# A change to a kernel

A Trainium2 kernel in Tile. Each change is traced through the code before it is run; then its result is given, and at the end why.

## The inputs

From the reference program:

~~~python
D_MODEL = 1024
BATCH = 1
SEQ = 512
DEPTH = 2
EPS = 1e-6
ROPE_THETA = 500000.0
Q_BLOCK = 128
D_FF = 2816
NEG_BIG = -1e30
FORCE_SCORE = 1e9
A_HEADS = 6
A_Q_RANK = 192
A_KV_RANK = 128
A_NOPE = 64
A_ROPE = 32
A_V = 64
B_HEADS = 6
B_KV_GROUPS = 2
B_HPG = B_HEADS // B_KV_GROUPS
B_DH = 64
B_ROT = B_DH // 4
CMP_LEN = 32
CMP_STRIDE = 16
SLC_LEN = 64
SLC_TOPN = 16
WINDOW = 512
C_HEADS = 4
C_DH = 32
C_ROT = C_DH // 4
MIX_WIDTH = A_HEADS * A_V + B_HEADS * B_DH + C_HEADS * 2 * C_DH
A_COLS = A_Q_RANK + A_KV_RANK + A_ROPE
B_COLS = B_HEADS * B_DH + 6 * B_KV_GROUPS * B_DH + 3 * B_HEADS
C_COLS = 3 * C_HEADS * 2 * C_DH
IN_COLS = A_COLS + B_COLS + C_COLS
kernel_name = 'hybrid_mla_nsa_diffattn_macaron'
~~~

The reference program's inputs, by name, type and shape:

~~~text
x: float32 [1, 512, 1024]
positions: int32 [1, 512]
ffn1_norm: float32 [2, 1024]
ffn1_wg: float32 [2, 1024, 2816]
ffn1_wu: float32 [2, 1024, 2816]
ffn1_wd: float32 [2, 2816, 1024]
mix_norm: float32 [2, 1024]
w_in: float32 [2, 1024, 2290]
mla_q_norm: float32 [2, 192]
mla_kv_norm: float32 [2, 128]
mla_w_uq: float32 [2, 192, 576]
mla_w_ukv: float32 [2, 128, 768]
nsa_pe_k: float32 [2, 32, 64]
nsa_pe_v: float32 [2, 32, 64]
nsa_phi_k1: float32 [2, 2048, 64]
nsa_phi_k2: float32 [2, 64, 64]
nsa_phi_v1: float32 [2, 2048, 64]
nsa_phi_v2: float32 [2, 64, 64]
diff_lq1: float32 [2, 32]
diff_lk1: float32 [2, 32]
diff_lq2: float32 [2, 32]
diff_lk2: float32 [2, 32]
diff_sub_norm: float32 [2, 64]
w_out: float32 [2, 1024, 1024]
ffn2_norm: float32 [2, 1024]
ffn2_wg: float32 [2, 1024, 2816]
ffn2_wu: float32 [2, 1024, 2816]
ffn2_wd: float32 [2, 2816, 1024]
final_norm: float32 [1024]
~~~

## The kernel

This version passes the check below.

~~~python
import math
from itertools import islice
from contextlib import ExitStack
import concourse.bass as bass
import concourse.tile as tile
from concourse import mybir
from concourse._compat import with_exitstack
F32 = mybir.dt.float32
F32R = mybir.dt.float32r
BF16 = mybir.dt.bfloat16
I32 = mybir.dt.int32
AF = mybir.ActivationFunctionType
ALU = mybir.AluOpType
AX = mybir.AxisListType
P = 128
T = 512
NT = T // P
D = 1024
KD = D // P
DFF = 2816
KF = DFF // P
L = 2
EPS = 1e-6
NB = 17
WPAD = 2 * (T + 32)
A_SCALE = 96.0 ** -0.5
B_SCALE = 64.0 ** -0.5
C_SCALE = 32.0 ** -0.5
INV_A = [float.fromhex(v) for v in (
    "0x1.0000000000000p+0", "0x1.c2ef780000000p-2", "0x1.8d27600000000p-3", "0x1.5dc95a0000000p-4",
    "0x1.3411900000000p-5", "0x1.0f53860000000p-6", "0x1.ddee9e0000000p-8", "0x1.a4ee400000000p-9",
    "0x1.72ba420000000p-10", "0x1.46831a0000000p-11", "0x1.1f91f00000000p-12", "0x1.fa8b860000000p-14",
    "0x1.be21880000000p-15", "0x1.88ec200000000p-16", "0x1.5a0f4e0000000p-17", "0x1.30c94e0000000p-18")]
INV_B = [float.fromhex(v) for v in (
    "0x1.0000000000000p+0", "0x1.8d27600000000p-3", "0x1.3411900000000p-5", "0x1.ddee9e0000000p-8",
    "0x1.72ba420000000p-10", "0x1.1f91f00000000p-12", "0x1.be21880000000p-15", "0x1.5a0f4e0000000p-17")]
INV_C = [float.fromhex(v) for v in (
    "0x1.0000000000000p+0", "0x1.3411900000000p-5", "0x1.72ba420000000p-10", "0x1.be21880000000p-15")]
T_POS = [(0, 0), (1, 0), (2, 0), (1, 384)]
C_ID, C_ONE, C_BLK, C_MSK, C_CM, C_C01, C_FRQ, C_SGN, C_END = 0, 128, 256, 384, 512, 640, 768, 771, 774
@with_exitstack
def tile_hybrid_trunk(ctx: ExitStack, tc: tile.TileContext, I, out, dbg=None):
    nc = tc.nc
    pe, ve, sc, gp, sy = nc.tensor, nc.vector, nc.scalar, nc.gpsimd, nc.sync
    cp = ctx.enter_context(tc.tile_pool(name="cp", bufs=1))
    wp = ctx.enter_context(tc.tile_pool(name="wp", bufs=1))
    bp = ctx.enter_context(tc.tile_pool(name="bp", bufs=1))
    tp = ctx.enter_context(tc.tile_pool(name="tp", bufs=1))
    sp = ctx.enter_context(tc.tile_pool(name="sp", bufs=1))
    pp = ctx.enter_context(tc.tile_pool(name="pp", bufs=1, space=bass.MemoryType.PSUM))
    dp = ctx.enter_context(tc.tile_pool(name="dp", bufs=1, space=bass.MemoryType.DRAM))
    uid = [0]
    def nm(s):
        uid[0] += 1
        return f"{s}_{uid[0]}"
    BANKS = {"m": 3, "s": 2, "t": 2, "o": 1}
    ALL = "mstmstmo"
    turn = [0]
    def psum(tags, shape=(P, T)):
        turn[0] += 1
        tag = tags[turn[0] % len(tags)]
        return pp.tile(list(shape), F32, tag=tag, name=nm("ps" + tag), bufs=BANKS[tag])
    def btile(dt=F32R, shape=(P, 2, T)):
        return bp.tile(list(shape), dt, tag="b", name=nm("b"), bufs=NB)
    PAIRS = {"qk": 8, "pt": 4}
    def pair(tag, dt=F32R):
        return bp.tile([P, 2, T], dt, tag=tag, name=nm(tag), bufs=PAIRS[tag])
    def tmp(dt=F32, shape=(P, T)):
        return tp.tile(list(shape), dt, tag="t", name=nm("t"), bufs=6)
    def wide():
        return tp.tile([P, 1280], F32, tag="pn", name=nm("pn"), bufs=4)
    def two():
        w = wide()
        return w[:, 0:T], w[:, T:2 * T]
    def loaded(src):
        t = tp.tile([P, T], F32, tag="xin", name=nm("xin"), bufs=2)
        sy.dma_start(t, src)
        return t
    def small(shape, tag, dt=F32, bufs=2):
        return sp.tile(list(shape), dt, tag=tag, name=nm(tag), bufs=bufs)
    def f32(ap):
        return ap.bitcast(F32) if ap.dtype == F32R else ap
    def split(src, hi, lo, scale=None, eng=ve):
        if scale is None:
            sc.copy(hi, src)
            return eng.tensor_tensor(lo, src, f32(hi), op=ALU.subtract)
        sc.mul(hi, src, scale)
        return eng.scalar_tensor_tensor(lo, src, scale, f32(hi), op0=ALU.mult, op1=ALU.subtract)
    def weights(src, rows=P, cols=8 * P, eng=gp):
        raw = wp.tile([P, 8 * P], F32, tag="raw", name=nm("raw"), bufs=2)
        sy.dma_start(raw[:rows, :cols], src)
        hl = wp.tile([P, 2, WPAD], F32R, tag="whl", name=nm("whl"), bufs=3)
        split(raw[:rows, :cols], hl[:rows, 0, :cols], hl[:rows, 1, :cols], eng=eng)
        return hl
    def move(dst, src):
        return sy.dma_start(f32(dst), f32(src))
    PASS = ((0, 0), (0, 1), (1, 0))
    def mm3(ps, pairs, first=True, last=True):
        n = len(pairs)
        for k, (w, x) in enumerate(pairs):
            for j, (a, b) in enumerate(PASS):
                pe.matmul(ps, w(a), x(b), start=first and k == 0 and j == 0, stop=last and k == n - 1 and j == 2)
    def rsqrt(ps, mul, r):
        ms, y = tmp(), tmp()
        ve.tensor_scalar(ms, ps, mul, EPS, op0=ALU.mult, op1=ALU.add)
        sc.activation(y, ms, AF.Ln)
        sc.activation(y, y, AF.Exp, scale=-0.5)
        ve.scalar_tensor_tensor(r, y, -0.5, y, op0=ALU.mult, op1=ALU.mult)
        ve.tensor_tensor(r, r, ms, op=ALU.mult)
        ve.scalar_tensor_tensor(r, r, 1.5, y, op0=ALU.add, op1=ALU.mult)
        return r
    cst = cp.tile([P, C_END], F32, name="cst")
    sy.dma_start(cst, I["consts"])
    ident = cst[:, C_ID:C_ID + P]
    ones = cst[:, C_ONE:C_ONE + P]
    blk = cst[:, C_BLK:C_BLK + P]
    cmask = cst[:, C_CM:C_CM + P].rearrange("p (i c) -> p i c", i=NT)
    c01 = cst[:, C_C01:C_C01 + P].rearrange("p (i c) -> p i c", i=NT)
    idb = cp.tile([P, P], BF16, name="idb")
    mskb = cp.tile([P, P], BF16, name="mskb")
    gp.tensor_copy(idb, ident)
    gp.tensor_copy(mskb, cst[:, C_MSK:C_MSK + P])
    gains = cp.tile([P, 3 * L + 1, KD], F32, name="gains")
    sy.dma_start(gains, I["gains"])
    xs = [I["xT"]]
    class Normed:
        def __init__(self, gi, final=False):
            self.gi, self.final, self.hl, self.acc = gi, final, [], None
            if xs[-1] is not I["xT"] or gi:
                xs.append(dp.tile([P, KD, T], F32, name=nm("xs")))
            self.keep = xs[-1]
        def take(self, m, x):
            if self.keep is not I["xT"] and not self.final:
                sy.dma_start(self.keep[:, m], x)
            g = gains[:, self.gi, m:m + 1]
            if self.final:
                if m % 2 == 0:
                    self.pair = btile(F32)
                gp.tensor_scalar(self.pair[:, m % 2], x, g, None, op0=ALU.mult)
                self.hl.append(self.pair[:, m % 2])
            else:
                t = btile()
                split(x, t[:, 0], t[:, 1], g)
                self.hl.append(t)
            sq = tmp()
            sc.activation(sq, x, AF.Square)
            if self.acc is not None:
                gp.tensor_tensor(sq, sq, self.acc, op=ALU.add)
            self.acc = sq
            if m == KD - 1:
                self.sum = psum("o")
                pe.matmul(self.sum, ones, self.acc, start=True, stop=True)
    tabs = dp.tile([3, 2, P, T], F32, name="tabs")
    def rotary():
        pos_i = tmp(I32)
        sy.dma_start(pos_i, I["positions"].broadcast_to([P, T]))
        pos = tmp()
        ve.tensor_copy(pos, pos_i)
        c1 = 6.28125
        c2 = float.fromhex("0x1.fb4p-10")
        c3 = 2 * math.pi - c1 - c2
        for g in range(3):
            n, r = two()
            ve.tensor_scalar(r, pos, cst[:, C_FRQ + g:C_FRQ + g + 1], None, op0=ALU.mult)
            ve.tensor_scalar(n, r, 1.0 / (2 * math.pi), 12582912.0, op0=ALU.mult, op1=ALU.add)
            ve.tensor_scalar(n, n, -12582912.0, None, op0=ALU.add)
            for c in (c1, c2, c3):
                ve.scalar_tensor_tensor(r, n, -c, r, op0=ALU.mult, op1=ALU.add)
            ve.tensor_scalar(r, r, 3.1415925, -3.1415925, op0=ALU.min, op1=ALU.max)
            s, h = two()
            sc.activation(s, r, AF.Sin)
            sc.activation(h, r, AF.Sin, scale=0.5)
            ve.tensor_scalar(s, s, cst[:, C_SGN + g:C_SGN + g + 1], None, op0=ALU.mult)
            ve.tensor_tensor(h, h, h, op=ALU.mult)
            ve.tensor_scalar(h, h, -2.0, 1.0, op0=ALU.mult, op1=ALU.add)
            sy.dma_start(tabs[g, 0], h)
            sy.dma_start(tabs[g, 1], s)
    last_silu = [None]
    def ffn(l, xn, wgu, wd, nxt, hook=None):
        rs = None
        hs = []
        for f in range(KF):
            if f == 4 and hook:
                hook()
            pss = []
            for j in range(2):
                w = weights(wgu[l, f, j], eng=ve)
                pj = psum(ALL)
                mm3(pj, [((lambda a, k=k: w[:, a, k * P:(k + 1) * P]), (lambda b, k=k: xn.hl[k][:, b])) for k in range(KD)])
                pss.append(pj)
            if rs is None:
                rs = rsqrt(xn.sum, 1.0 / D, small([P, T], "rstd"))
            g, u = two()
            ve.tensor_tensor(g, pss[0], rs, op=ALU.mult)
            last_silu[0] = sc.activation(g, g, AF.Silu)
            ve.tensor_tensor(u, pss[1], rs, op=ALU.mult)
            gp.tensor_tensor(u, u, g, op=ALU.mult)
            ht = pair("qk") if f < 8 else pair("pt") if f < 12 else btile()
            split(u, ht[:, 0], ht[:, 1])
            hs.append(ht)
        for m in range(KD):
            py = psum(ALL)
            for c0 in range(0, KF, 8):
                n = min(8, KF - c0)
                w = weights(wd[l, m, :, c0 * P:(c0 + n) * P], cols=n * P, eng=ve)
                mm3(py, [((lambda a, k=k: w[:, a, k * P:(k + 1) * P]),
                          (lambda b, k=k: hs[c0 + k][:, b])) for k in range(n)],
                    first=c0 == 0, last=c0 + n == KF)
            x = loaded(xn.keep[:, m])
            xo = tmp()
            ve.scalar_tensor_tensor(xo, py, 0.5, x, op0=ALU.mult, op1=ALU.add)
            nxt.take(m, xo)
    SWAP16 = [(i + 16) % 32 for i in range(32)]
    SWAP8 = [i + 8 if i < 8 else i - 8 if i < 16 else i for i in range(32)]
    SWAP4 = [i + 4 if i < 4 else i - 4 if i < 8 else i for i in range(32)]
    def rope(src, cos, sin, swap, r0=0, r1=P):
        t, sw = tmp()[r0:r1], tmp()[r0:r1]
        ve.stream_shuffle(sw, src, swap)
        ve.tensor_tensor(t, src, cos[r0:r1], op=ALU.mult)
        gp.tensor_tensor(sw, sw, sin[r0:r1], op=ALU.mult)
        gp.tensor_tensor(t, t, sw, op=ALU.add)
        return t
    def tables(g, by):
        t = btile(F32)
        for j in range(2):
            gp.tensor_tensor(t[:, j], loaded(tabs[g, j]), by, op=ALU.mult)
        return t[:, 0], t[:, 1]
    def mm(*args, **kw):
        return tc.keep_in_program_order(pe.matmul(*args, **kw))
    def mm3y(ps, pairs):
        n = len(pairs)
        for k, (w, x) in enumerate(pairs):
            for j, (a, b) in enumerate(PASS):
                mm(ps, w(a), x(b), start=k == j == 0, stop=k == n - 1 and j == 2)
                yield
    def turn_tile(dst, src, idn):
        return tc.keep_in_program_order(pe.transpose(dst, src, idn))
    def scores(passes, out):
        w = wide()
        pn = [w[:, 0:128], w[:, 128:384], w[:, 384:768], w[:, 768:1280]]
        sm = small([P, NT], "sm", bufs=4)
        for i in range(NT):
            n = (i + 1) * P
            ps = psum("s")
            for j, (q, k) in enumerate(passes):
                mm(ps[:, :n], q[:, i * P:n], k[:, :n], start=j == 0, stop=False)
            mm(ps[:, n - P:n], idb, mskb, start=False, stop=True)
            nmx = small([P, 1], "nmx", bufs=8)
            ve.reduce_max(nmx, ps[:, :n], axis=AX.X, negate=True)
            sc.activation(pn[i], ps[:, :n], AF.Exp, bias=nmx, accum_out=sm[:, i:i + 1])
            if i == NT - 1:
                out += [pn, sm]
            yield
    def turned(pn, pt):
        for b in range(3):
            bank = psum("t")
            for j in range(NT):
                bb, c = T_POS[j]
                if bb != b:
                    continue
                for i in range(j, NT):
                    o = c + (i - j) * P
                    turn_tile(bank[:, o:o + P], pn[i][:, j * P:(j + 1) * P], ident)
            n = 2 * P if b == 2 else T
            t = pair("pt") if b < 2 else tp.tile([P, 2, 2 * P], F32R, tag="pt2", name=nm("pt2"), bufs=2)
            split(bank[:, :n], t[:, 0, :n], t[:, 1, :n])
            pt.append(t)
            yield
    def weigh(po, pt, v, first, last):
        for j in range(NT):
            b, c = T_POS[j]
            ph, pl = (pt[b][:, k, c:c + T - j * P] for k in range(2))
            mm(po[:, j * P:], v[:, j], ph, start=first and j == 0, stop=False, skip_group_check=True)
            mm(po[:64, j * P:], v[:, j, 0:64], pl, start=False, stop=last and j == NT - 1, skip_group_check=True)
            if j == 0:
                yield
        yield
    def fold(po, dst):
        sc.copy(dst, po[64:128])
        ve.tensor_tensor(dst, po[0:64], dst, op=ALU.add)
    def scale_rows(pn, f):
        for i in range(NT):
            if i < 2:
                sc.mul(pn[i], pn[i], f[:, i:i + 1])
            else:
                ve.tensor_scalar(pn[i], pn[i], f[:, i:i + 1], None, op0=ALU.mult)
    def period(front, back, items, order):
        n = sum(k for k, _ in items)
        queue = [g for _, g in items]
        done, dots = 0, 0
        def work(upto):
            nonlocal done
            while queue and done < upto:
                if next(queue[0], queue) is queue:
                    queue.pop(0)
                else:
                    done += 1
        total = order.count(".")
        for c in order:
            if c == ".":
                dots += 1
                work(n * dots / total)
            elif c == "f" and front:
                next(front, None)
            elif c == "b" and back:
                next(back, None)
        for g in (front, back):
            for _ in g or ():
                pass
        while queue:
            for _ in queue.pop(0):
                pass
    def mix(l, xn, nxt):
        xg = xn.hl
        with tc.issue_after(last_silu[0].ins):
            table_set = sc.preload_act_table_set("natural_log_exp_and_others")
        rs = []
        S = {}
        ot = [None] * 8
        def norm():
            with tc.issue_after(table_set.ins):
                rs.append(rsqrt(xn.sum, 1.0 / D, small([P, T], "rstd")))
            ps = psum("t")
            for i in range(NT):
                pe.transpose(ps[:, i * 32:(i + 1) * 32], rs[0][:32, i * P:(i + 1) * P], ident[:32, :32])
            rn = small([P, NT], "rn")
            ve.tensor_copy(rn, ps[:, :P].rearrange("p (i c) -> p i c", i=NT)[:, :, 0])
            rs.append(rn)
        def project(c, done):
            w = weights(I["w_in"][l, c])
            pj = psum("m")
            yield from mm3y(pj, [((lambda a, k=k: w[:, a, k * P:(k + 1) * P]), (lambda b, k=k: xg[k][:, b])) for k in range(KD)])
            done(pj)
        def project0(c, tags, done):
            w = weights(I["w_in"][l, c])
            pj = psum(tags)
            mm3(pj, [((lambda a, k=k: w[:, a, k * P:(k + 1) * P]), (lambda b, k=k: xg[k][:, b])) for k in range(KD)])
            if not rs:
                norm()
            done(pj)
        def scaled(pj, by):
            t = tmp()
            ve.tensor_tensor(t, pj, by, op=ALU.mult)
            return t
        def halves(t, scale=None):
            hl = btile()
            n = t.shape[0]
            split(t, hl[:n, 0], hl[:n, 1], scale)
            return hl
        def park(t):
            d = dp.tile([P] + list(t.shape[1:]), F32, name=nm("park"))
            sy.dma_start(d, f32(t))
            return d
        def values(w2, key):
            w = [weights(w2[l, p]) for p in range(2)]
            v = S[key] = [btile(shape=(P, NT, 2, P)) for _ in range(2)]
            for i in range(NT):
                if i % 2 == 0:
                    pj = psum("m")
                o = 2 * P * (i % 2)
                yield from mm3y(pj[:, o:o + 2 * P], [((lambda a, k=k: xg[k][:, a, i * P:(i + 1) * P]),
                                                      (lambda b, k=k: w[k // 4][:, b, k % 4 * 2 * P:(k % 4 + 1) * 2 * P])) for k in range(KD)])
                if i % 2:
                    for j in (i - 1, i):
                        for c in range(2):
                            src = pj[:, (j % 2 * 2 + c) * P:(j % 2 * 2 + c + 1) * P].rearrange("p (h d) -> p h d", h=2)
                            split(src, v[c][:, j, :, 0:64], v[c][:, j, :, 64:128], rs[1][:, j:j + 1])
        def gathered(po, n, s):
            if s == 0:
                S["of"] = tmp()
            fold(po, S["of"][64 * s:64 * s + 64])
            if s == 1:
                ot[n] = halves(S["of"])
        def c_init():
            S["tab"] = tables(2, rs[0])
            dl = small([P, 4, 32], "dl", bufs=1)
            sy.dma_start(dl, I["diff_l"][l:l + 1].broadcast_to([P, 4, 32]))
            dn = S["dn"] = small([P, 1], "dn")
            sy.dma_start(dn, I["sub_norm"][l])
            lam0 = 0.8 - 0.6 * math.exp(-0.3 * l)
            ve.tensor_tensor(dl[:, 0:2], dl[:, 0:2], dl[:, 2:4], op=ALU.mult)
            le = small([P, 2], "le")
            ve.reduce_sum(le, dl[:, 0:2], axis=AX.X)
            sc.activation(le, le, AF.Exp)
            nlam = S["nlam"] = small([P, 1], "nlam")
            ve.tensor_tensor(nlam, le[:, 1:2], le[:, 0:1], op=ALU.subtract)
            ve.tensor_scalar(nlam, nlam, -lam0, None, op0=ALU.add)
            ve.tensor_scalar(dn, dn, 1.0 - lam0, None, op0=ALU.mult)
        def c_done(c):
            def done(pj):
                if "tab" not in S:
                    c_init()
                S[c] = park(halves(rope(pj, *S["tab"], SWAP4), C_SCALE if c < 14 else None))
            return done
        def c_proj(c):
            project0(c, "mos", c_done(c))
        def c_load(h):
            a, s = h // 2, h % 2
            qk = S["cqk", h] = [pair("qk"), pair("qk")]
            for c in range(2):
                src = S[12 + 2 * c + a][64 * s:64 * s + 64].rearrange("(m r) j n -> j r m n", m=2)
                for j in range(3):
                    move(qk[c][32 * j:32 * j + 32], src[PASS[j][1 - c]])
        def c_front(h):
            qk = S["cqk", h]
            pns = []
            for m in range(2):
                o = []
                yield from scores([(qk[0][:96, m], qk[1][:96, m])], o)
                ve.reciprocal(o[1], o[1])
                pns.append(o)
            (p1, s1), (p2, s2) = pns
            ve.tensor_scalar(s2, s2, S["nlam"], None, op0=ALU.mult)
            for j in range(NT):
                sc.mul(p2[j], p2[j], s2[:, j:j + 1])
                ve.scalar_tensor_tensor(p1[j], p1[j], s1[:, j:j + 1], p2[j], op0=ALU.mult, op1=ALU.add)
            S["c", h] = p1
        def c_back(h):
            a, s = h // 2, h % 2
            pt = []
            yield from turned(S["c", h], pt)
            po = psum("o")
            yield from weigh(po, pt, S["cv"][a][:, :, s], True, True)
            if s == 0:
                S["of"] = tmp()
            fold(po, S["of"][64 * s:64 * s + 64])
            if s == 1:
                q = S["csq"] = tmp()
                S["cof"] = S["of"]
                sc.activation(q, S["of"], AF.Square)
        def c_norm(a):
            pj = psum("t")
            mm(pj, blk, S["csq"], start=True, stop=True)
            of = S["cof"]
            ve.tensor_tensor(of, of, rsqrt(pj, 1.0 / 64, tmp()), op=ALU.mult)
            ot[a] = park(halves(of, S["dn"]))
            yield
        def a_query0(pj):
            mg = S["mg"] = small([P, 3], "mg")
            sy.dma_start(mg, I["mla_g"][l])
            t = scaled(pj, rs[0])
            q = S["aq0"] = tmp()
            sc.activation(q, t, AF.Square)
            S["ca0"] = halves(t, mg[:, 0:1])
        def a_query1(pj):
            mg = S["mg"]
            t = S["at1"] = scaled(pj, rs[0])
            q = S["aq1"] = tmp()
            sc.activation(q[:64], t[:64], AF.Square)
            ca1 = S["ca1"] = halves(t[:64], mg[:64, 1:2])
            kp = rope(t[64:96], loaded(tabs[0, 0]), loaded(tabs[0, 1]), SWAP16, 64, 96)
            split(kp, ca1[64:96, 0], ca1[64:96, 1])
        def a_norm():
            pq = psum("t")
            mm(pq, ones, S["aq0"], start=True, stop=False)
            mm(pq, ones[:64], S["aq1"][:64], start=False, stop=True)
            rq = rsqrt(pq, 1.0 / 192, tmp())
            ta = S["ta"] = btile(F32)
            ve.tensor_scalar(ta[0:64, 0], rq[0:64], A_SCALE, None, op0=ALU.mult)
            for j in range(2):
                ve.scalar_tensor_tensor(ta[64:96, j], loaded(tabs[0, j])[64:96], A_SCALE, rq[64:96], op0=ALU.mult, op1=ALU.mult)
            yield
            gps = psum("t")
            for i in range(NT):
                turn_tile(gps[:, i * 32:(i + 1) * 32], S["at1"][96:128, i * P:(i + 1) * P], ident[96:128, 96:128])
            gate = S["gate"] = small([P, NT, 32], "gate", bufs=1)
            gf = gate.rearrange("p i c -> p (i c)")
            sc.activation(gf, gps[:, :P], AF.Exp, scale=-1.0)
            ve.tensor_scalar(gf, gf, 1.0, None, op0=ALU.add)
            ve.reciprocal(gf, gf)
            yield
        def a_latent0(pj):
            t = S["at2"] = scaled(pj, rs[0])
            q = S["aq2"] = tmp()
            sc.activation(q, t, AF.Square)
        def a_latent1():
            t = S["at2"]
            pk = psum("t")
            mm(pk, ones, S["aq2"], start=True, stop=True)
            rk = rsqrt(pk, 1.0 / P, tmp())
            ve.scalar_tensor_tensor(t, t, S["mg"][:, 2:3], rk, op0=ALU.mult, op1=ALU.mult)
            S["ca2"] = halves(t)
            yield
        def a_values(a):
            ca2 = S["ca2"]
            w = S["wa", a] = weights(I["w_a"][l, a], cols=640)
            pj = psum("m")
            for i in range(NT):
                yield from mm3y(pj[:, i * P:(i + 1) * P], [((lambda b: ca2[:, b, i * P:(i + 1) * P]), (lambda c: w[:, c, 384:512]))])
            v = S["av", a] = bp.tile([P, NT, 2, P], F32R, tag="qk", name=nm("qk"), bufs=PAIRS["qk"])
            p4 = pj.rearrange("p (i h d) -> p i h d", i=NT, h=2)
            split(p4, v[:, :, :, 0:64], v[:, :, :, 64:128])
        def a_keys(a):
            ca1, ca2, w = S["ca1"], S["ca2"], S["wa", a]
            pk = psum("m")
            yield from mm3y(pk, [((lambda c: w[:, c, 512:640]), (lambda b: ca2[:, b]))])
            for j in range(2):
                k = S["ak", 2 * a + j] = pair("qk")
                split(pk[64 * j:64 * j + 64], k[0:64, 0], k[0:64, 1])
                move(k[64:96], ca1[64:96])
        def a_query(h):
            a, s = h // 2, h % 2
            w, ca0, ca1, ta = S["wa", a], S["ca0"], S["ca1"], S["ta"]
            q = S["aq", h] = pair("qk")
            pj = psum("m")
            yield from mm3y(pj[:96], [((lambda c: w[:, c, 96 * s:96 * s + 96]), (lambda b: ca0[:, b])),
                                      ((lambda c: w[:64, c, 192 + 96 * s:192 + 96 * s + 96]), (lambda b: ca1[:64, b]))])
            t, sw = tmp(), tmp()
            ve.tensor_tensor(t[:96], pj[:96], ta[:96, 0], op=ALU.mult)
            ve.stream_shuffle(sw[64:96], pj[64:96], SWAP16)
            gp.tensor_tensor(sw[64:96], sw[64:96], ta[64:96, 1], op=ALU.mult)
            gp.tensor_tensor(t[64:96], t[64:96], sw[64:96], op=ALU.add)
            split(t[:96], q[:96, 0], q[:96, 1])
        def a_front(h):
            q, k = S["aq", h], S["ak", h]
            o = []
            yield from scores([(q[:96, b], k[:96, c]) for c, b in PASS], o)
            pn, sm = S["a", h] = o
            ve.reciprocal(sm, sm)
            scale_rows(pn, sm)
        def a_back(h):
            a, s = h // 2, h % 2
            pt = []
            yield from turned(S["a", h][0], pt)
            po = psum("o")
            yield from weigh(po, pt, S["av", a][:, :, s], True, True)
            gathered(po, 2 + a, s)
            if s == 1 and a < 2:
                ot[2 + a] = park(ot[2 + a])
        def b_rope(c):
            def done(pj):
                if "tabb" not in S:
                    S["tabb"] = tables(1, rs[0])
                S["b", c] = park(halves(rope(pj, *S["tabb"], SWAP8), B_SCALE if c < 6 else None))
            return project(c, done)
        def b_token():
            def done(pj):
                S["b", 9] = park(halves(scaled(pj, rs[0])))
            return project(9, done)
        def compress(n):
            d, phi, pe_t = (S["b", 8], I["phi_k1"], I["pe_k"]) if n == "k" else (S["b", 9], I["phi_v1"], I["pe_v"])
            pt = small([64, 32], "pe", bufs=1)
            sy.dma_start(pt, pe_t[l])
            ph = small([64, 2, 32], "peh", F32R, bufs=1)
            split(pt, ph[:, 0], ph[:, 1])
            xt = wp.tile([P, 2, WPAD], F32R, tag="whl", name=nm("whl"), bufs=3)
            k = xt.rearrange("p j (g n) -> p j g n", g=2)
            src = d.rearrange("(g d) j n -> d j g n", g=2)
            pb = ph.unsqueeze(2).broadcast_to([64, 2, 2, 32])
            for j in range(2):
                move(k[0:64, j, :, 0:T], src[:, j])
                move(k[64:128, j, :, 0:T - 8], src[:, j, :, 8:])
                move(k[0:64, j, :, T:], pb[:, j])
                move(k[64:128, j, :, T:T + 24], pb[:, j, :, 8:])
            xk = xt.rearrange("p j (g n b) -> p j g n b", g=2, b=16)
            w = weights(phi[l])
            pj = psum("m")
            p3 = pj[:, :68].rearrange("p (g n) -> p g n", g=2)
            yield from mm3y(p3, [((lambda a, b=b: w[:, a, b * P:(b + 1) * P]), (lambda a, b=b: xk[:, a, :, :, b])) for b in range(8)])
            y1 = small([64, 2, 34], "y1", bufs=1)
            sc.copy(y1, p3[64:128])
            bias = small([64, 1], "cb")
            ve.tensor_tensor(bias, p3[0:64, 0, 32:33], y1[:, 0, 33:34], op=ALU.add)
            z = small([64, 2, 32], "cz", bufs=1)
            gp.memset(z, 0.0)
            ve.scalar_tensor_tensor(z[:, :, 0:31], p3[0:64, :, 0:31], bias, y1[:, :, 1:32], op0=ALU.add, op1=ALU.add)
            e = small([64, 2, 32], "ce", bufs=1)
            sc.activation(e, z, AF.Exp, scale=-1.0)
            ve.tensor_scalar(e, e, 1.0, None, op0=ALU.add)
            ve.reciprocal(e, e)
            ve.tensor_tensor(z, z, e, op=ALU.mult)
            zh = S["z", n] = small([64, 2, 64], "czh", F32R)
            split(z.rearrange("p g c -> p (g c)"), zh[:, 0], zh[:, 1])
        def b_queries(i):
            q = pair("qk")
            src = S["b", 3 + i].rearrange("(s d) j n -> j d s n", s=2)
            for j in range(2):
                move(q[64 * j:64 * j + 64], src[j])
            S["q", 2 * i], S["q", 2 * i + 1] = q[:, 0], q[:, 1]
        def compressed0():
            zk, zv = S["z", "k"], S["z", "v"]
            p2h = weights(I["phi2"][l], 64, 192)
            pj = psum("m")
            yield from mm3y(pj[:, :64], [((lambda a: p2h[:64, a, 0:128]), (lambda b: zk[:, b]))])
            kc = S["kc"] = small([P, 2, 2, 32], "kc", F32R, bufs=1)
            split(pj[:, :64].rearrange("p (g c) -> p g c", g=2), kc[:, :, 0], kc[:, :, 1])
            pj = psum("m")
            for g in range(2):
                yield from mm3y(pj[:32, 64 * g:64 * g + 64], [((lambda a: zv[:, a, 32 * g:32 * g + 32]), (lambda b: p2h[:64, b, 128:192]))])
            vc = small([32, 2, P], "vc", F32R, bufs=1)
            split(pj[:32, :P].rearrange("p (g d) -> p g d", g=2), vc[:, :, 0:64], vc[:, :, 64:128])
            vca = S["vca"] = small([P, 6, P], "vca", F32R, bufs=1)
            gp.memset(f32(vca), 0.0)
            for h in range(6):
                r = 32 * (h % 4)
                move(vca[r:r + 32, h], vc[:, h // 3])
        def compressed1():
            kc = S["kc"]
            S["ct"] = []
            for i0 in (0, 2):
                t = tmp()
                S["ct"].append(t)
                t4 = t[:, :384].rearrange("p (i h c) -> p i h c", i=2, h=6)
                for i in range(2):
                    p4 = psum("m")[:, :384].rearrange("p (h b c) -> p h b c", h=6, b=2)
                    for h in range(6):
                        mm(p4[:, h], S["q", h][:, (i0 + i) * P:(i0 + i + 1) * P], kc[:, h // 3], start=True, stop=True)
                        yield
                    ve.tensor_tensor(t4[:, i], p4[:, :, 0], cmask[:, i0 + i].unsqueeze(1).broadcast_to([P, 6, 32]), op=ALU.add)
                    ve.tensor_tensor(t4[:, i], p4[:, :, 1], t4[:, i], op=ALU.add)
                mx = small([P, 2, 6], "cmx")
                ve.reduce_max(mx, t4, axis=AX.X)
                ve.tensor_tensor(t4, t4, mx.unsqueeze(3).broadcast_to([P, 2, 6, 32]), op=ALU.subtract)
                sc.activation(t[:, :384], t[:, :384], AF.Exp)
                ve.reduce_sum(mx, t4, axis=AX.X)
                ve.reciprocal(mx, mx)
                gc = S["gate"][:, i0:i0 + 2, 0:18].rearrange("p i (h b) -> p i h b", b=3)[:, :, :, 0]
                ve.tensor_tensor(mx, mx, gc, op=ALU.mult)
                gp.tensor_tensor(t4, t4, c01[:, i0:i0 + 2].unsqueeze(2).broadcast_to([P, 2, 6, 32]), op=ALU.mult)
                gp.tensor_tensor(t4, t4, mx.unsqueeze(3).broadcast_to([P, 2, 6, 32]), op=ALU.mult)
        def compressed2():
            pca = S["pca"] = [btile(), btile()]
            cb = [psum("t"), psum("t")]
            for i in range(NT):
                t, o, r = S["ct"][i // 2], i * P, i % 2 * 192
                turn_tile(cb[0][:, o:o + P], t[:, r:r + P], ident)
                turn_tile(cb[1][:64, o:o + P], t[:, r + P:r + 192], ident)
            split(cb[0], pca[0][:, 0], pca[0][:, 1])
            split(cb[1][:64], pca[1][:64, 0], pca[1][:64, 1])
            yield
        def b_keys(c, g):
            k = S["k", c, g] = btile()
            for d in range(2):
                S["last"] = move(k[64 * d:64 * d + 64], S["b", 6 + c][64 * g:64 * g + 64])
        def b_front(h, c):
            k = S["k", c, h // 3]
            o = []
            yield from scores([(S["q", h], k[:, j]) for j in range(2)], o)
            pn, sm = S["b", h, c] = o
            ve.reciprocal(sm, sm)
            ve.tensor_tensor(sm, sm, S["gate"][:, :, 3 * h + 1 + c], op=ALU.mult)
            scale_rows(pn, sm)
        def b_back(h, c):
            g, s = h // 3, h % 2
            pt = []
            yield from turned(S["b", h, c][0], pt)
            if c == 0:
                S["po"] = psum("o")
            po = S["po"]
            yield from weigh(po, pt, S["bv"][c][:, :, g], c == 0, False)
            if c == 1:
                n = P if h < 4 else 64
                pa, va = S["pca"][h // 4], S["vca"]
                mm(po, va[:n, h], pa[:n, 0], start=False, stop=False, skip_group_check=True)
                mm(po[:64], va[:n, h, 0:64], pa[:n, 1], start=False, stop=True, skip_group_check=True)
                gathered(po, 5 + h // 2, s)
        def out_init():
            S["x"] = []
            with tc.issue_after(S["last"].ins):
                for i in range(4):
                    t = btile()
                    move(t, ot[i])
                    ot[i] = t
                for m in range(0, KD, 2):
                    t = btile(F32)
                    sy.dma_start(t, xn.keep[:, m:m + 2])
                    S["x"] += [t[:, 0], t[:, 1]]
        def out_part(m, c0, tags="m"):
            x = S["x"]
            w = weights(I["w_out"][l, m, :, c0 * P:(c0 + 4) * P], cols=4 * P, eng=ve if c0 else gp)
            py = psum(tags)
            yield from mm3y(py, [((lambda a, k=k: w[:, a, k * P:(k + 1) * P]), (lambda b, k=k: ot[c0 + k][:, b])) for k in range(4)])
            ve.tensor_tensor(x[m], py, x[m], op=ALU.add)
            if c0:
                nxt.take(m, x[m])
        def do(f, *args):
            f(*args)
            return
            yield
        CP, AP, BP = "f.f..f.f.bf.bf.bf.bf.b...", "ff.b.f.b.f.b.b.b..", "ff.b.f.b.f.b.b.b."
        P1 = lambda c, done: (24, project(c, done))
        BR = lambda c: (24, b_rope(c))
        c_proj(12), c_proj(14)
        project0(0, "mos", a_query0), project0(1, "mos", a_query1)
        c_proj(13)
        c_load(0), c_load(1)
        AV, AK, AQ = (lambda a: (12, a_values(a))), (lambda a: (3, a_keys(a))), (lambda h: (6, a_query(h)))
        period(c_front(0), None, [P1(15, c_done(15)), (2, a_norm()), (96, values(I["w_vc"], "cv"))], CP)
        c_load(2)
        period(c_front(1), c_back(0), [P1(2, a_latent0), BR(8)], CP)
        c_load(3)
        period(c_front(2), c_back(1), [(1, a_latent1()), (24, b_token())], CP)
        period(c_front(3), c_back(2), [AV(0), AK(0), (1, c_norm(0)), AQ(0), BR(3), AQ(1)], CP)
        period(a_front(0), c_back(3), [BR(4), BR(5)], AP)
        period(a_front(1), a_back(0), [AV(1), AK(1), AQ(2), (1, c_norm(1)), (24, compress("k")), AQ(3)], AP)
        period(a_front(2), a_back(1), [BR(6), BR(7)], AP)
        V = values(I["w_vb"], "bv")
        period(a_front(3), a_back(2), [AV(2), AK(2), AQ(4), (24, compress("v")), AQ(5)], AP)
        for i in range(3):
            b_queries(i)
        b_keys(0, 0), b_keys(1, 0)
        period(a_front(4), a_back(3), [(48, islice(V, 48)), (9, compressed0())], AP)
        period(a_front(5), a_back(4), [(16, islice(V, 16)), (24, compressed1()), (32, V)], AP)
        out_init()
        n = [(h, c) for h in range(6) for c in range(2)]
        part = (st for m in range(KD) for st in out_part(m, 0))
        O = lambda k: (k, islice(part, k))
        period(b_front(0, 0), a_back(5), [O(8), (1, compressed2())], BP)
        for j in range(12):
            if j == 4:
                b_keys(0, 1), b_keys(1, 1)
            period(b_front(*n[j + 1]) if j < 11 else None, b_back(*n[j]), [O(8)], BP)
        for _ in part:
            pass
        for m in range(KD):
            for _ in out_part(m, 4, ALL):
                pass
    nx = Normed(0)
    for m in range(KD):
        nx.take(m, loaded(I["xT"][:, m]))
    for l in range(L):
        xn, nx = nx, Normed(3 * l + 1)
        ffn(l, xn, I["ffn1_gu"], I["ffn1_d"], nx, rotary if l == 0 else None)
        if dbg == "ffn1":
            break
        xn, nx = nx, Normed(3 * l + 2)
        mix(l, xn, nx)
        if dbg == "mix":
            break
        xn, nx = nx, Normed(3 * l + 3, l == L - 1)
        ffn(l, xn, I["ffn2_gu"], I["ffn2_d"], nx)
    if dbg:
        for m in range(KD):
            sy.dma_start(out[:, m], loaded(nx.keep[:, m]))
        return
    rs = rsqrt(nx.sum, 1.0 / D, small([P, T], "rstd"))
    for m in range(KD):
        o = tmp()
        (gp if m % 3 == 2 else ve).tensor_tensor(o, nx.hl[m], rs, op=ALU.mult)
        sy.dma_start(out[:, m], o)
def _consts():
    import numpy as np
    c = np.zeros((P, C_END), np.float32)
    i = np.arange(P)
    c[:, C_ID:C_ID + P] = np.eye(P)
    c[:, C_ONE:C_ONE + P] = 1.0
    c[:, C_BLK:C_BLK + P] = (i[:, None] // 64 == i[None, :] // 64)
    c[:, C_MSK:C_MSK + P] = np.where(i[None, :] > i[:, None], -1e30, 0.0)
    for t in range(NT):
        q = t * P + i[:, None]
        j = np.arange(32)[None, :]
        ok = (16 * j + 31 <= q) & (j < 31)
        c[:, C_CM + 32 * t:C_CM + 32 * t + 32] = np.where(ok, 0.0, -1e30)
        c[:, C_C01 + 32 * t:C_C01 + 32 * t + 32] = ok
    for g, (inv, per) in enumerate(((INV_A, 32), (INV_B, 64), (INV_C, 32))):
        n = len(inv)
        for p in range(P):
            r = p % per
            if r < 2 * n:
                c[p, C_FRQ + g] = inv[r % n]
                c[p, C_SGN + g] = -1.0 if r < n else 1.0
    return c
def _lay(inputs):
    import numpy as np
    v = {k: np.asarray(a) for k, a in inputs.items()}
    o = {"consts": _consts()}
    o["xT"] = v["x"][0].T.reshape(KD, P, T).transpose(1, 0, 2)
    o["positions"] = v["positions"]
    g = [v[n][l] for l in range(L) for n in ("ffn1_norm", "mix_norm", "ffn2_norm")] + [v["final_norm"]]
    o["gains"] = np.stack(g).reshape(3 * L + 1, KD, P).transpose(2, 0, 1)
    for f in ("ffn1", "ffn2"):
        w = np.stack([v[f + "_wg"], v[f + "_wu"]], 1)
        o[f + "_gu"] = w.reshape(L, 2, KD, P, KF, P).transpose(0, 4, 1, 3, 2, 5).reshape(L, KF, 2, P, KD * P)
        o[f + "_d"] = v[f + "_wd"].reshape(L, KF, P, KD, P).transpose(0, 3, 2, 1, 4).reshape(L, KD, P, KF * P)
    B, C = 352, 352 + 1170
    cols = list(range(0, 128)) + list(range(128, 192)) + list(range(320, 352))
    gates = list(range(B + 1152, B + 1170))
    wi = v["w_in"]
    pad = np.zeros((L, D, 14), np.float32)
    bq = list(range(B, B + 384))
    kv = B + 384
    part = {n: list(range(kv + 128 * j, kv + 128 * j + 128)) for j, n in enumerate(("kc", "vc", "ks", "vs", "kw", "vw"))}
    rest = list(range(192, 320)) + bq + part["ks"] + part["kw"] + part["kc"] + part["vc"] + part["vs"] + part["vw"] + list(range(C, C + 768))
    w = np.concatenate([wi[:, :, cols], wi[:, :, gates], pad, wi[:, :, rest]], 2)
    wk = w.reshape(L, 2, KD // 2, P, 18, P)
    o["w_in"] = w.reshape(L, KD, P, 18, P).transpose(0, 3, 2, 1, 4).reshape(L, 18, P, KD * P)[:, :16]
    for n, c in (("w_vb", 10), ("w_vc", 16)):
        o[n] = wk[:, :, :, :, c:c + 2].transpose(0, 1, 3, 2, 4, 5).reshape(L, 2, P, KD * P)
    zero = np.zeros((L, 64), np.float32)
    o["mla_g"] = np.stack([v["mla_q_norm"][:, :P], np.concatenate([v["mla_q_norm"][:, P:], zero], 1), v["mla_kv_norm"]], 2)
    uq = np.concatenate([v["mla_w_uq"], np.zeros((L, 64, 576), np.float32)], 1).reshape(L, 2, P, 3, 192)
    kvw = v["mla_w_ukv"].reshape(L, P, 3, 2, 2, 64)
    o["w_a"] = np.concatenate([uq[:, 0], uq[:, 1], kvw[:, :, :, :, 1].reshape(L, P, 3, P), kvw[:, :, :, :, 0].reshape(L, P, 3, P)],
                              3).transpose(0, 2, 1, 3)
    for n in "kv":
        ph = v[f"nsa_phi_{n}1"].reshape(L, 2, 2, 8, 64, 64)
        o[f"phi_{n}1"] = ph.transpose(0, 2, 4, 3, 1, 5).reshape(L, P, 8 * P)
        o[f"pe_{n}"] = v[f"nsa_pe_{n}"].transpose(0, 2, 1)
    o["phi2"] = np.concatenate([v["nsa_phi_k2"], v["nsa_phi_k2"], v["nsa_phi_v2"]], 2)
    o["diff_l"] = np.stack([v["diff_lq1"], v["diff_lq2"], v["diff_lk1"], v["diff_lk2"]], 1)
    o["sub_norm"] = np.concatenate([v["diff_sub_norm"], v["diff_sub_norm"]], 1)[:, :, None]
    rows = list(range(768, 1024)) + list(range(768))
    wo = v["w_out"][:, rows]
    o["w_out"] = wo.reshape(L, KD, P, KD, P).transpose(0, 3, 2, 1, 4).reshape(L, KD, P, KD * P)
    return {k: np.ascontiguousarray(a) for k, a in o.items()}
def kernel(**inputs):
    import numpy as _np
    import concourse.bacc as _bacc
    import concourse.tile as _tile
    from concourse import mybir as _mybir
    from concourse.bass_utils import run_bass_kernel_spmd as _run
    nc = _bacc.Bacc("TRN2", target_bir_lowering=False, num_devices=1)
    arrays, args = {}, {}
    for name, a in _lay(inputs).items():
        arrays[f"in_{name}_dram"] = a
        args[name] = nc.dram_tensor(f"in_{name}_dram", a.shape, _mybir.dt.from_np(a.dtype), kind="ExternalInput").ap()
    out = nc.dram_tensor("out_0_dram", (P, KD, T), F32, kind="ExternalOutput").ap()
    with _tile.TileContext(nc, schedule_with_timeline_sim=True) as tc:
        tile_hybrid_trunk(tc, args, out)
    r = _run(nc, [arrays], core_ids=[0])
    got = r.results[0]["out_0_dram"]
    return _np.ascontiguousarray(got.transpose(1, 0, 2).reshape(D, T).T[None])
~~~

## The check

Each version is built for the chip and then run in the instruction-level simulator with its race detector on. The run must end, and the outputs must be finite and agree with the reference within bounds. A version can fail by a data race, a semaphore race, a deadlock, NaN or inf, wrong values, a read of memory that it has not written, or a refusal by the build. The simulator fills memory that was never written with NaN and refuses most reads of bytes that still belong to an earlier tile. Tile gives a tile its slot at its first write; tiles of one tag take their slots in the order in which the code first writes them, while other ready work may be reordered; a deadlock over slots is found when the kernel is built.

## Change 1, to the kernel above

~~~diff
--- before.py
+++ after.py
@@ -102,8 +102,8 @@
                 pe.matmul(ps, w(a), x(b), start=first and k == 0 and j == 0, stop=last and k == n - 1 and j == 2)
     def rsqrt(ps, mul, r):
         ms, y = tmp(), tmp()
+        sc.activation(y, ps, AF.Ln, bias=epst, scale=mul)
         ve.tensor_scalar(ms, ps, mul, EPS, op0=ALU.mult, op1=ALU.add)
-        sc.activation(y, ms, AF.Ln)
         sc.activation(y, y, AF.Exp, scale=-0.5)
         ve.scalar_tensor_tensor(r, y, -0.5, y, op0=ALU.mult, op1=ALU.mult)
         ve.tensor_tensor(r, r, ms, op=ALU.mult)
@@ -120,6 +120,8 @@
     mskb = cp.tile([P, P], BF16, name="mskb")
     gp.tensor_copy(idb, ident)
     gp.tensor_copy(mskb, cst[:, C_MSK:C_MSK + P])
+    epst = cp.tile([P, 1], F32, name="epst")
+    gp.memset(epst, EPS)
     gains = cp.tile([P, 3 * L + 1, KD], F32, name="gains")
     sy.dma_start(gains, I["gains"])
     xs = [I["xT"]]
@@ -147,9 +149,9 @@
             if self.acc is not None:
                 gp.tensor_tensor(sq, sq, self.acc, op=ALU.add)
             self.acc = sq
-            if m == KD - 1:
-                self.sum = psum("o")
-                pe.matmul(self.sum, ones, self.acc, start=True, stop=True)
+        def total(self, product):
+            self.sum = psum("o")
+            product(self.sum, ones, self.acc, start=True, stop=True)
     tabs = dp.tile([3, 2, P, T], F32, name="tabs")
     def rotary():
         pos_i = tmp(I32)
@@ -189,6 +191,7 @@
                 mm3(pj, [((lambda a, k=k: w[:, a, k * P:(k + 1) * P]), (lambda b, k=k: xn.hl[k][:, b])) for k in range(KD)])
                 pss.append(pj)
             if rs is None:
+                xn.total(pe.matmul)
                 rs = rsqrt(xn.sum, 1.0 / D, small([P, T], "rstd"))
             g, u = two()
             ve.tensor_tensor(g, pss[0], rs, op=ALU.mult)
@@ -213,12 +216,12 @@
     SWAP16 = [(i + 16) % 32 for i in range(32)]
     SWAP8 = [i + 8 if i < 8 else i - 8 if i < 16 else i for i in range(32)]
     SWAP4 = [i + 4 if i < 4 else i - 4 if i < 8 else i for i in range(32)]
-    def rope(src, cos, sin, swap, r0=0, r1=P):
+    def rope(src, cos, sin, swap, r0=0, r1=P, eng=gp):
         t, sw = tmp()[r0:r1], tmp()[r0:r1]
         ve.stream_shuffle(sw, src, swap)
         ve.tensor_tensor(t, src, cos[r0:r1], op=ALU.mult)
-        gp.tensor_tensor(sw, sw, sin[r0:r1], op=ALU.mult)
-        gp.tensor_tensor(t, t, sw, op=ALU.add)
+        eng.tensor_tensor(sw, sw, sin[r0:r1], op=ALU.mult)
+        eng.tensor_tensor(t, t, sw, op=ALU.add)
         return t
     def tables(g, by):
         t = btile(F32)
@@ -318,26 +321,36 @@
         S = {}
         ot = [None] * 8
         def norm():
+            xn.total(mm)
             with tc.issue_after(table_set.ins):
                 rs.append(rsqrt(xn.sum, 1.0 / D, small([P, T], "rstd")))
+        def norm_token():
             ps = psum("t")
             for i in range(NT):
-                pe.transpose(ps[:, i * 32:(i + 1) * 32], rs[0][:32, i * P:(i + 1) * P], ident[:32, :32])
+                turn_tile(ps[:, i * 32:(i + 1) * 32], rs[0][:32, i * P:(i + 1) * P], ident[:32, :32])
             rn = small([P, NT], "rn")
             ve.tensor_copy(rn, ps[:, :P].rearrange("p (i c) -> p i c", i=NT)[:, :, 0])
             rs.append(rn)
-        def project(c, done):
-            w = weights(I["w_in"][l, c])
+        def project(c, done, eng=gp):
+            w = weights(I["w_in"][l, c], eng=eng)
             pj = psum("m")
             yield from mm3y(pj, [((lambda a, k=k: w[:, a, k * P:(k + 1) * P]), (lambda b, k=k: xg[k][:, b])) for k in range(KD)])
             done(pj)
-        def project0(c, tags, done):
-            w = weights(I["w_in"][l, c])
-            pj = psum(tags)
-            mm3(pj, [((lambda a, k=k: w[:, a, k * P:(k + 1) * P]), (lambda b, k=k: xg[k][:, b])) for k in range(KD)])
-            if not rs:
-                norm()
-            done(pj)
+        def project2(c0, c1):
+            cs = []
+            for c in (c0, c1):
+                w = weights(I["w_in"][l, c], eng=ve)
+                cs.append((c, w, psum("m")))
+            for part in (range(KD - 1), range(KD - 1, KD)):
+                for c, w, pj in cs:
+                    for k in part:
+                        for j, (a, b) in enumerate(PASS):
+                            f = pe.matmul if c == c0 and k == j == 0 else mm
+                            f(pj, w[:, a, k * P:(k + 1) * P], xg[k][:, b], start=k == j == 0, stop=k == KD - 1 and j == 2)
+                    if c == c0 and part[0] == 0:
+                        norm()
+            for c, w, pj in cs:
+                c_done(c, ve)(pj)
         def scaled(pj, by):
             t = tmp()
             ve.tensor_tensor(t, pj, by, op=ALU.mult)
@@ -351,8 +364,8 @@
             d = dp.tile([P] + list(t.shape[1:]), F32, name=nm("park"))
             sy.dma_start(d, f32(t))
             return d
-        def values(w2, key):
-            w = [weights(w2[l, p]) for p in range(2)]
+        def values(w2, key, eng=gp):
+            w = [weights(w2[l, p], eng=eng) for p in range(2)]
             v = S[key] = [btile(shape=(P, NT, 2, P)) for _ in range(2)]
             for i in range(NT):
                 if i % 2 == 0:
@@ -386,14 +399,12 @@
             ve.tensor_tensor(nlam, le[:, 1:2], le[:, 0:1], op=ALU.subtract)
             ve.tensor_scalar(nlam, nlam, -lam0, None, op0=ALU.add)
             ve.tensor_scalar(dn, dn, 1.0 - lam0, None, op0=ALU.mult)
-        def c_done(c):
+        def c_done(c, eng=gp):
             def done(pj):
                 if "tab" not in S:
                     c_init()
-                S[c] = park(halves(rope(pj, *S["tab"], SWAP4), C_SCALE if c < 14 else None))
+                S[c] = park(halves(rope(pj, *S["tab"], SWAP4, eng=eng), C_SCALE if c < 14 else None))
             return done
-        def c_proj(c):
-            project0(c, "mos", c_done(c))
         def c_load(h):
             a, s = h // 2, h % 2
             qk = S["cqk", h] = [pair("qk"), pair("qk")]
@@ -436,8 +447,7 @@
             ot[a] = park(halves(of, S["dn"]))
             yield
         def a_query0(pj):
-            mg = S["mg"] = small([P, 3], "mg")
-            sy.dma_start(mg, I["mla_g"][l])
+            mg = S["mg"]
             t = scaled(pj, rs[0])
             q = S["aq0"] = tmp()
             sc.activation(q, t, AF.Square)
@@ -470,6 +480,8 @@
             ve.reciprocal(gf, gf)
             yield
         def a_latent0(pj):
+            mg = S["mg"] = small([P, 3], "mg")
+            sy.dma_start(mg, I["mla_g"][l])
             t = S["at2"] = scaled(pj, rs[0])
             q = S["aq2"] = tmp()
             sc.activation(q, t, AF.Square)
@@ -680,17 +692,25 @@
         CP, AP, BP = "f.f..f.f.bf.bf.bf.bf.b...", "ff.b.f.b.f.b.b.b..", "ff.b.f.b.f.b.b.b."
         P1 = lambda c, done: (24, project(c, done))
         BR = lambda c: (24, b_rope(c))
-        c_proj(12), c_proj(14)
-        project0(0, "mos", a_query0), project0(1, "mos", a_query1)
-        c_proj(13)
+        CP, AP, BP = "f.f..f.f.bf.bf.bf.bf.b...", "ff.b.f.b.f.b.b.b..", "ff.b.f.b.f.b.b.b."
+        P1 = lambda c, done: (24, project(c, done))
+        BR = lambda c: (24, b_rope(c))
+        AV, AK, AQ = (lambda a: (12, a_values(a))), (lambda a: (3, a_keys(a))), (lambda h: (6, a_query(h)))
+        project2(12, 14)
         c_load(0), c_load(1)
-        AV, AK, AQ = (lambda a: (12, a_values(a))), (lambda a: (3, a_keys(a))), (lambda h: (6, a_query(h)))
-        period(c_front(0), None, [P1(15, c_done(15)), (2, a_norm()), (96, values(I["w_vc"], "cv"))], CP)
+        V = values(I["w_vc"], "cv", ve)
+        for c in (13, 15):
+            for _ in project(c, c_done(c, ve), ve):
+                pass
+        norm_token()
+        for _ in V:
+            pass
+        period(c_front(0), None, [P1(2, a_latent0), P1(0, a_query0)], CP)
         c_load(2)
-        period(c_front(1), c_back(0), [P1(2, a_latent0), BR(8)], CP)
+        period(c_front(1), c_back(0), [(1, a_latent1()), P1(1, a_query1), BR(8)], CP)
         c_load(3)
-        period(c_front(2), c_back(1), [(1, a_latent1()), (24, b_token())], CP)
-        period(c_front(3), c_back(2), [AV(0), AK(0), (1, c_norm(0)), AQ(0), BR(3), AQ(1)], CP)
+        period(c_front(2), c_back(1), [(2, a_norm()), (24, b_token()), AV(0), AK(0)], CP)
+        period(c_front(3), c_back(2), [AQ(0), (1, c_norm(0)), BR(3), AQ(1)], CP)
         period(a_front(0), c_back(3), [BR(4), BR(5)], AP)
         period(a_front(1), a_back(0), [AV(1), AK(1), AQ(2), (1, c_norm(1)), (24, compress("k")), AQ(3)], AP)
         period(a_front(2), a_back(1), [BR(6), BR(7)], AP)
@@ -698,8 +718,9 @@
         period(a_front(3), a_back(2), [AV(2), AK(2), AQ(4), (24, compress("v")), AQ(5)], AP)
         for i in range(3):
             b_queries(i)
-        b_keys(0, 0), b_keys(1, 0)
+        b_keys(0, 0)
         period(a_front(4), a_back(3), [(48, islice(V, 48)), (9, compressed0())], AP)
+        b_keys(1, 0)
         period(a_front(5), a_back(4), [(16, islice(V, 16)), (24, compressed1()), (32, V)], AP)
         out_init()
         n = [(h, c) for h in range(6) for c in range(2)]
@@ -733,6 +754,7 @@
         for m in range(KD):
             sy.dma_start(out[:, m], loaded(nx.keep[:, m]))
         return
+    nx.total(pe.matmul)
     rs = rsqrt(nx.sum, 1.0 / D, small([P, T], "rstd"))
     for m in range(KD):
         o = tmp()
~~~

### Trace

1. The hunks in order.
 - `rsqrt`: the Ln reads `ps` directly with `bias=epst, scale=mul`; `ms` is still formed on VectorE.
 - `epst`: new [128,1] F32 tile in `cp`, memset to EPS.
 - `Normed`: the sum matmul leaves `take` for `total(product)`; bank tag "o" (bufs 1), and `acc` (tag "t") lives longer.
 - `ffn`: `xn.total(pe.matmul)` after both `pss` of the first trip.
 - `rope`, `project`, `values`, `c_done`: engine argument.
 - `norm` calls `total(mm)`; the token transposes become `norm_token`; `project2` replaces `project0`.
 - `mg` load moves from `a_query0` to `a_latent0`.
 - The period schedule is reordered; `b_keys(1, 0)` comes one period later.
 - Tail: `nx.total(pe.matmul)` before the final `rsqrt`.

2. `rsqrt`. Does every caller fit the [128,1] bias? The `ps` arguments are `xn.sum`, `nx.sum`, `pj`, `pq` and `pk`, all [128,512]. The Trainium skill's ScalarE page gives `func(scale * in + bias)` with a [128,1] pointer bias and PSUM operands. `gp.memset(epst, EPS)` writes an SBUF tile ahead of every read, and its value equals the old addend. `ps` now has two readers, ScalarE and VectorE; Tile serialises same-bank pairs of two engines. Closed.

3. `acc` lifetime. After `take(7, ...)` the last `acc` stays in one of six "t" slots until `total`. In `ffn` no `tmp()` comes between them (the hook is at f == 4). In `mix`, `project2` reaches `norm()` with none before it. `rsqrt` then takes two more. Closed.

4. The "o" bank in `ffn`. `BANKS` gives "o" one bank. The first trip runs `pj = psum(ALL)` twice and only then `xn.total`, which runs `self.sum = psum("o")`. Can one of the two `pj` tiles itself be tag "o"? `ALL = "mstmstmo"` has length 8 and index 7 is "o"; the tag is `tags[turn[0] % len(tags)]`, and every `psum` call raises `turn`. The counter has to be followed.

5. First `ffn`. `turn` is 0, since `take` no longer calls `psum`. The two calls give 1 ("s") and 2 ("t"); `total` gives 3. No conflict. The call uses 22*2 = 44 for gate/up, 1 for `total` and 8 for `py`: 53. `rotary` uses none. `turn` is 53 when `mix` begins.

6. Calls in `mix`.
 - `project2` 2, `total` 1, projections 13 and 15: 2, `norm_token` 1, `w_vc` values 2 (i = 0 and 2): 8.
 - `scores` makes 4 each: C heads 4*2*4 = 32, A heads 6*4 = 24, B 12*4 = 48: 104.
 - `turned` makes 3 each. C backs 4*(3+1) = 16, A backs 6*(3+1) = 24, B backs 12*3 plus 6 `po` at c == 0 = 42: 82.
 - Other projections: 2, 0, 1 (3), `BR` of 8, 3, 4, 5, 6, 7 (6), `b_token` (1): 10.
 - `a_norm` 2, `a_latent1` 1, `c_norm` twice: 5.
 - `a_values` 3, `a_keys` 3, `a_query` 6: 12.
 - `compress` 2, `compressed0` 2, `compressed1` 4, `compressed2` 2: 10.
 - `w_vb` values: 2.
 - `out_part(m, 0)` 8 and `out_part(m, 4, ALL)` 8: 16.
 Sum: 8+104+82+10+5+12+10+2+16 = 249.

7. Could a generator be left unfinished and change that count? `period` drains `front`, `back` and `queue` at its end. `V` has 4*24 = 96 yields, taken as 48, 16 and the rest; `part` has 8*12 = 96 yields against 13*8 = 104 offered, and a closing loop drains it. The C values loop `for _ in V` ends too. The order of calls does not alter the total. The count stands at 249.

8. Second `ffn` (ffn2, l = 0). `turn` starts at 53 + 249 = 302, and 302 mod 8 is 6. First trip:
 - j = 0: turn 303, 303 mod 8 = 7, tag "o". `mm3` writes this `pj`, which takes the only "o" bank.
 - j = 1: turn 304, index 0, tag "m".
 - `xn.total(pe.matmul)`: turn 305, tag "o" again; it needs the bank that `pss[0]` holds.
 What releases `pss[0]`? Its only reader is `ve.tensor_tensor(g, pss[0], rs, op=ALU.mult)`. That needs `rs`, which is `rsqrt(xn.sum, ...)`, which needs the matmul into `self.sum`, which needs the bank. The cycle is closed: sum waits for the release of `pss[0]`, its reader waits for `rs`, and `rs` waits for sum.

9. Can reordering break it? Tiles of one tag are first written in code order, so `self.sum` cannot take "o" ahead of `pss[0]`. With one bank there is no second slot. In the old code the sum was written in `take`, ahead of `pss[0]`, so `pss[0]` merely waited for `rsqrt`. Moving the sum behind the pair creates the cycle.

10. `project2` and the "o" bank in `mix`. Both projections use tag "m" (3 banks), and `norm()` takes "o" after earlier `py` tiles, whose only reader is the `x` addition. No cycle. Each `m` bank has its own single group with `start` at k == j == 0, so `first_mm` clears nothing of the other. The one `pe.matmul` outside program order is the first write of c0's bank, and the later accumulations depend on it. Closed.

11. `rs[1]`. `values` is a generator, so its body, with its `rs[1]` read, runs in `for _ in V`, after `norm_token()`. Its weights are likewise loaded there, after 13 and 15. `norm_token` reads `rs[0]`, appended in `norm`. Closed.

12. `mg` and the "t" slots. `P1(2, a_latent0)` precedes `P1(0, a_query0)` in one queue, so `S["mg"]` exists and its DMA is issued first. At `a_latent1`, `at2`, `aq2` and `aq0` are held and `rsqrt` adds three, 6 of 6; `aq2` is free after the `pk` matmul. At `a_norm`, `aq0` and `aq1` go with the `pq` matmuls, leaving `at1` and `of` plus three: 5. No hold beyond six.

13. `b_keys(1, 0)` later: its first reader is `b_front(0, 1)`, after `out_init`. `S["b", 7]` is parked by `BR(7)` two periods earlier. `S["last"]` is still set before `out_init`. Closed.

14. Weighing. Arithmetic, operands and names hold. The slot cycle of step 8 is fixed by the counter and holds on every schedule: the second `ffn` puts `pss[0]` in the one "o" bank in front of the sum on which its reader depends. The forecast is a deadlock over slots, found while the kernel is built.

Verdict before the run: it deadlocks (chance of passing: 4 in 100).

### Result

The version deadlocked.

~~~text
DeadlockException: Deadlock detected!
Tile peh_1977_12126 (needed by I-12127, InstTensorCopy from kernel.py::85) is waiting for a slot of tag 'peh' of pool 'sp' (bufs=1); all of that tag's slots are held by peh_1900_11770.
Tile cz_1989_12195 (needed by I-12196, InstMemset from kernel.py::577) is waiting for a slot of tag 'cz' of pool 'sp' (bufs=1); all of that tag's slots are held by cz_1912_11839.
Tile xin_1268_7687 (needed by I-7688, InstDMACopy from kernel.py::77) is waiting for a slot of tag 'xin' of pool 'tp' (bufs=2); all of that tag's slots are held by xin_1246_7502, xin_1257_7594.
Tile pso_1065_5973 (needed by I-5974, InstMatmult from kernel.py::154) is waiting for a slot of tag 'o' of pool 'pp' (bufs=1); all of that tag's slots are held by pso_1061_5918.
Tile psm_1097_6201 (needed by I-6202, InstMatmult from kernel.py::102) is waiting for a slot of tag 'm' of pool 'pp' (bufs=3); all of that tag's slots are held by psm_1064_5948, psm_1076_6027, psm_1089_6133.
Tile whl_1107_6296 (needed by I-6297, InstTensorCopy from kernel.py::85) is waiting for a slot of tag 'whl' of pool 'wp' (bufs=3); all of that tag's slots are held by whl_1091_6160, whl_1096_6198, whl_1104_6266.
Tile pst_1105_6269 (needed by I-6270, InstMatmult from kernel.py::102) is waiting for a slot of tag 't' of pool 'pp' (bufs=2); all of that tag's slots are held by pst_1073_5997, pst_1084_6095.
Tile raw_1114_6362 (needed by I-6363, InstDMACopy from kernel.py::91) is waiting for a slot of tag 'raw' of pool 'wp' (bufs=2); all of that tag's slots are held by raw_1106_6294, raw_1111_6332.
If the tiles on a line above must be live at the same time, raise bufs= for their tag or give some of them another tag.
  line 840, in kernel: with _tile.TileContext(nc, schedule_with_timeline_sim=True) as tc:
~~~

## Trying a fix

Step 8 found this fault: pso_1065_5973, the sum's bank first written at line 154, waits for tag 'o', bufs=1, held by pso_1061_5918, the first pair's product. The repair must keep that pair off "o" and leave the sum behind it.

~~~diff
--- before.py
+++ after.py
@@ -188,5 +188,5 @@
             for j in range(2):
                 w = weights(wgu[l, f, j], eng=ve)
-                pj = psum(ALL)
+                pj = psum("mst" if rs is None else ALL)
                 mm3(pj, [((lambda a, k=k: w[:, a, k * P:(k + 1) * P]), (lambda b, k=k: xn.hl[k][:, b])) for k in range(KD)])
                 pss.append(pj)
~~~

In the first trip rs is None for both products, so neither can take "o" at any counter value; two consecutive turns modulo 3 also give them different tags. The sum can then be written and rs computed, which frees the pair. The counter advances as before, so later tags are unchanged, and the three tags used have at least two banks each. The main risk is a fault in the reordered mix that the deadlock hid, such as a race or wrong values. Chance of passing: 85 in 100.

The patched version passed the check.

The pass confirms that keeping the first pair off "o" ends the slot cycle, and that the reordered `mix` brought no race or wrong value in the simulator; the patched version was not run on a chip. The patch cures the fault for the check and gives up only the "o" bank for that pair. "The repair must keep that pair off" is too strong: a sum in a free bank of another tag would also break the cycle.

## Why change 1 failed

The deciding rule is that of slots: a tile waits at its first write until a slot of its tag is free, and `BANKS` gives "o" one. A tile whose only reader needs a later tile of the same one-slot tag therefore never frees it. Before the change `take` wrote the sum ahead of the pair, so no product stood between the sum and its bank with a reader that waited for that sum.

On a chip. The build stops while the instructions are being ordered, so no program exists and nothing reaches a chip.

The trace in hindsight. The forecast was right. Step 8 decided it, resting on the counts of steps 5 to 7, which stand when recounted: 53, 249 and 303 mod 8 = 7. One remark of step 9 is false: in the old code the counter stood one higher here (303), because the first `take` loop also called `psum`, so `pss[0]` of this `ffn` was call 304, tag "m", and waited for no "o" slot. The forecast does not rest on it. The result shows that the build found no way out of the cycle; that no other write order could escape it rests on the slot rule. The "t" slot count of step 12 gets no contrary sign: the message lists no wait for tag "t" of pool `tp`, and the patched version keeps that schedule and was built. No second fault appeared.

To carry over. When a matmul whose result is needed to release an earlier PSUM tile is moved behind that tile's first write, run the rotating tag counter to every call site, not only the first, and check that the tiles waiting for its result never hold every slot of the tag of its own output; with a one-slot tag, one such tile is enough.
